# A change to a kernel

A Trainium2 kernel in Tile. Each change is traced through the code before it is run; then its result is given, and at the end why.

## The inputs

From the reference program:

~~~python
D_MODEL = 1024
BATCH = 1
SEQ = 512
DEPTH = 2
HEAD_DIM = 64
GMLP_WIDTH = D_MODEL // 4
GMLP_GROUPS = GMLP_WIDTH // HEAD_DIM
GMLP_CHUNK = 128
DSA_WIDTH = 3 * D_MODEL // 8
DSA_HEADS = DSA_WIDTH // HEAD_DIM
DSA_PATTERNS = ((128, 1), (512, 4), (2048, 16))
DSA_BLOCK = 64
GDN_WIDTH = D_MODEL - GMLP_WIDTH - DSA_WIDTH
GDN_HEADS = GDN_WIDTH // HEAD_DIM
GDN_CONV = 5
GDN_CHUNK = 64
ROT_DIM = HEAD_DIM // 4
ROPE_THETA = 500000.0
N_EXPERTS = 16
D_EXPERT = D_MODEL
EC_CAPACITY = 2
PLE_DIM = 256
NORM_EPS = 1e-6
MASK_VALUE = -1e30
IN_SPLITS = (GMLP_WIDTH, GMLP_WIDTH, DSA_WIDTH, DSA_WIDTH, DSA_WIDTH,
             3 * GDN_WIDTH, GDN_WIDTH, 2 * GDN_HEADS, 2 * GDN_HEADS)
IN_WIDTH = sum(IN_SPLITS)
MIX_WIDTH = GMLP_WIDTH + DSA_WIDTH + GDN_WIDTH
kernel_name = 'hybrid_bidir_encoder_block'
F32 = jnp.float32
~~~

The reference program's inputs, by name, type and shape:

~~~text
x: float32 [1, 512, 1024]
p: float32 [2, 1, 512, 256]
positions: int32 [1, 512]
g_mix: float32 [2, 1024]
w_in: float32 [2, 1024, 3224]
ln_v_g: float32 [2, 4, 64]
ln_v_b: float32 [2, 4, 64]
w_s: float32 [2, 4, 128, 128]
b_s: float32 [2, 4, 128]
q_norm_g: float32 [2, 64]
k_norm_g: float32 [2, 64]
conv_w: float32 [2, 5, 1152]
a_log: float32 [2, 2, 6]
dt_bias: float32 [2, 2, 6]
o_norm_g: float32 [2, 64]
w_out: float32 [2, 1024, 1024]
g_ffn: float32 [2, 1024]
w_router: float32 [2, 1024, 16]
w_e_gate: float32 [2, 16, 1024, 1024]
w_e_up: float32 [2, 16, 1024, 1024]
w_e_down: float32 [2, 16, 1024, 1024]
w_ple: float32 [2, 256, 1024]
g_ple: float32 [2, 1024]
g_ple_gate: float32 [2, 1024]
w_ple_gate: float32 [2, 1024, 1024]
~~~

## The kernel

This version passes the check below. Parts that the changes do not touch are left out, as marked.

~~~python
import math
from collections import deque
from contextlib import ExitStack
from itertools import chain
import numpy as np
import concourse.bass as bass
import concourse.tile as tile
from concourse import mybir
F32 = mybir.dt.float32
F32R = mybir.dt.float32r
I32 = mybir.dt.int32
AF = mybir.ActivationFunctionType
ALU = mybir.AluOpType
AX = mybir.AxisListType
PSUM = bass.MemoryType.PSUM
DRAM = bass.MemoryType.DRAM
D = 1024
S = 512
DEPTH = 2
NT = S // 128
KD = D // 128
# ... lines 22 to 24 left out
NE = 16
CAP = 64
C = 32
NCH = S // C
EPS = 1e-6
THETA = 500000.0
# ... lines 31 to 39 stand in the diff
    r = np.arange(128)
    same = (r[:, None] // C) == (r[None, :] // C)
    loc = r % C
    b = np.arange(C)
    parts = {}
    parts["ident"] = np.eye(128)
    parts["iota"] = np.broadcast_to(np.arange(1, CAP + 1)[None, :], (128, CAP))
    parts["mgt"] = same & (r[:, None] > r[None, :])
    parts["mlt"] = same & (r[:, None] < r[None, :])
# ... lines 49 to 65 stand in the diff
        (np.float32(THETA) ** (-np.arange(8, dtype=np.float32) * np.float32(2.0) / np.float32(16)))[None, :], (128, 8))
    parts["upto"] = r[:, None] <= r[None, :]
    parts["ones"] = np.ones((128, 128))
    off, cols = {}, []
    o = 0
    for k, v in parts.items():
        v = np.asarray(v, np.float32).reshape(128, -1)
        off[k] = (o, v.shape[1])
        cols.append(v)
        o += v.shape[1]
    d = np.abs(r[:, None] - (np.arange(S + 384)[None, :] - 384))
    cnt = (d <= 64).astype(np.int64) + ((d % 4 == 0) & (d <= 256)) + (d % 16 == 0)
    am = np.where(cnt > 0, np.log(np.maximum(cnt, 1)), -1e30).astype(np.float32)
    return np.ascontiguousarray(np.concatenate(cols, 1)), off, am
# ... lines 80 to 90 stand in the diff
    def __init__(self, ctx, tc, A, out, dbg=None, layers=DEPTH, stop=None):
        self.ctx, self.tc, self.nc, self.A, self.out = ctx, tc, tc.nc, A, out
        self.dbg = dbg or {}
        self.layers = layers
        self.stop = stop
        self.halves = None
        self.cp = ctx.enter_context(tc.tile_pool(name="const", bufs=1))
        self.ps = ctx.enter_context(tc.tile_pool(name="ps", bufs=1, space=PSUM))
    def mark(self, label):
        pass
    def tap(self, name, ap):
        if name in self.dbg:
            self.nc.sync.dma_start(self.dbg[name], ap)
    def pb(self, shape, name, dtype=F32):
        return self.ps.tile(shape, dtype, tag="b", name=name, bufs=2)
    def pc(self, shape, name, dtype=F32):
        return self.ps.tile(shape, dtype, tag="c", name=name, bufs=2)
    def pg(self, shape, name, dtype=F32):
        return self.ps.tile(shape, dtype, tag="g", name=name, bufs=4)
    def slot(self, name):
        return self.cp.tile([128, 2048], F32, tag="slot", name=name, bufs=SLOTS)
    def gslot(self, name):
        return self.cp.tile([128, 2048], F32, tag="gslot", name=name, bufs=2)
# ... lines 114 to 121 left out
    def small(self, shape, name, bufs=1):
        return self.sm.tile(shape, F32, tag="s_" + name, name=name, bufs=bufs)
    def cst(self, name):
        o, n = COFF[name]
        return self.const[:, o:o + n] if o < CKEEP else self.mconst[:, o - CKEEP:o - CKEEP + n]
    def ppar(self, l, name):
        o, n = PP[name]
        return self.pp[:, l, o:o + n]
# ... lines 130 to 136 left out
        v.tensor_scalar(x, ss, scale, eps, op0=ALU.mult, op1=ALU.add)
# ... lines 138 to 140 left out
        for _ in range(3):
# ... lines 142 to 149 left out
        v.tensor_scalar(x, ss, scale, eps, op0=ALU.mult, op1=ALU.add)
# ... lines 151 to 153 left out
        for _ in range(3):
# ... lines 155 to 157 left out
        nc, cp, A = self.nc, self.cp, self.A
        self.const = cp.tile([128, CKEEP], F32, name="cst")
        self.ident = self.cst("ident")
# ... lines 161 to 168 left out
        nc, A = self.nc, self.A
# ... lines 170 to 184 left out
        pi = self.cp.tile([128, NT], I32, name="pos_i")
# ... lines 186 to 215 left out
    def split(self, hi, lo, src, scale=1.0):
        self.nc.scalar.activation(rr_(hi), src, AF.Copy, scale=scale)
# ... lines 218 to 222 left out
        ts = slice(t * 128, (t + 1) * 128)
        for half in range(2):
# ... lines 225 to 229 left out
    def wtile(self, src, cols, nk=KD):
        tv = self.slot("w")[:, :nk * cols].rearrange("p (k n) -> p k n", k=nk)
        self.nc.sync.dma_start(tv, src.rearrange("(k p) n -> p k n", p=128))
        return tv
    def wplan(self, specs):
        self.wq, self.wraw = list(specs), []
        self.wload()
    def wload(self, small=False):
        if self.wq:
            src, cols, nk = self.wq.pop(0)
            if small:
                kp = nk // 4
                raw = [self.t(1 + i % 2, [128, kp, cols], "wraw") for i in range(4)]
                for i in range(4):
                    self.nc.sync.dma_start(raw[i], src[i * kp * 128:(i + 1) * kp * 128, :]
                                           .rearrange("(k p) n -> p k n", p=128))
                self.wraw.append((raw, cols, nk))
            else:
                self.wraw.append(([self.wtile(src, cols, nk)], cols, nk))
    def wnext(self, ahead=True, small=False, gain=None, pieces=1, dve=0):
        raw, cols, nk = self.wraw.pop(0)
        n = nk * cols
        if n <= 1024:
            both = self.slot("whl")
            hi, lo = (both[:, i * 1024:i * 1024 + n] for i in range(2))
        else:
            hi, lo = self.slot("whi")[:, :n], self.slot("wlo")[:, :n]
        hi, lo = (a.rearrange("p (k n) -> p k n", k=nk) for a in (hi, lo))
        kp = nk // len(raw)
        for i, w in enumerate(raw):
            ks = slice(i * kp, (i + 1) * kp)
            step = max(kp // pieces, 1)
            for j, k in enumerate(range(0, kp, step)):
                ks = slice(i * kp + k, i * kp + k + step)
                wk = w[:, k:k + step]
                if gain is not None:
                    self.nc.gpsimd.tensor_tensor(wk, wk, gain[:, ks, None].to_broadcast([128, step, cols]), op=ALU.mult)
                self.nc.scalar.activation(rr_(hi[:, ks, :]), wk, AF.Copy)
                e = self.nc.vector if dve and j % dve == dve - 1 else self.nc.gpsimd
                e.tensor_tensor(rr_(lo[:, ks, :]), wk, hi[:, ks, :], op=ALU.subtract)
# ... lines 270 to 275 stand in the diff
        pe.matmul(p, lh, rl, start=False, stop=False)
        pe.matmul(p, ll, rh, start=False, stop=last)
    def proj_tok(self, w, t, name):
        cols = sum(hi.shape[2] for hi, _ in w)
        p = self.pb([128, cols], name)
# ... lines 281 to 286 left out
    def proj_cols(self, p, w, t, ks, k0=0):
        ts = slice(t * 128, (t + 1) * 128)
        for k in ks:
            self.mm3(p, rr_(self.xh[k // 4][:, k % 4, ts]), rr_(self.xl[k // 4][:, k % 4, ts]),
                     w[0][:, k - k0, :], w[1][:, k - k0, :], k == 0, k == KD - 1)
    def mixer(self, l):
        nc, tc, A = self.nc, self.tc, self.A
        with tc.tile_pool(name=f"mix{l}", bufs=1, reuse_waits="tile") as mp:
# ... lines 295 to 297 left out
            self.p2 = lambda shape, name: mp.tile(shape, F32, tag="p2", name=name, bufs=2)
# ... lines 299 to 321 left out
            tv = lambda name: self.slot(name).rearrange("p (k n) -> p k n", k=4)
# ... lines 323 to 334 left out
            wq = self.wnext(ahead=False)
            next(qkv, None)
            self.gdn_inv(l)
            self.gmlp_out(l)
            if l == 0:
                self.trig()
# ... lines 341 to 353 stand in the diff
        def piece(gen):
            nonlocal last
            with ExitStack() as st:
                if last is not None:
                    st.enter_context(self.tc.issue_after(last))
                r = next(gen, None)
# ... lines 360 to 366 left out
    def interleave(self, lead, fill):
        piece, owed = self.in_order(), 0.0
        for _ in range(INIT):
            piece(fill)
        while True:
            r = piece(lead)
            if r is None:
                return
            owed += r
            while owed > OWED:
                r = piece(fill)
                if r is None:
                    break
                owed -= r
# ... lines 381 to 383 left out
        v, act, pe, pool_e = nc.vector, nc.scalar, nc.tensor, nc.gpsimd
        at = [self.slot("att") for _ in range(3)]
# ... lines 386 to 396 left out
        gT = self.small([128, 2], "gT")
        pool_e.tensor_scalar(gT[:, 0:1], self.ppar(l, "qk_g")[:, 0:1], 0.125, None, op0=ALU.mult)
        pool_e.tensor_copy(gT[:, 1:2], self.ppar(l, "qk_g")[:, 1:2])
# ... lines 400 to 439 left out
        self.wload(small=True)
# ... lines 441 to 445 left out
        nc, A = self.nc, self.A
        v, act, pe, pool_e = nc.vector, nc.scalar, nc.tensor, nc.gpsimd
# ... lines 448 to 477 left out
    def gmlp_out(self, l):
# ... lines 479 to 484 left out
        for j in range(2):
# ... lines 486 to 494 left out
            for t in range(NT):
                pe.transpose(pt[:, t, :], ya[:, t, :], self.ident)
            self.split(self.yTa[0][:, j, :], self.yTa[1][:, j, :], pt.rearrange("p t c -> p (t c)"), 0.5)
    def attn_v(self, l, wv):
        self.mark("attn_v")
        for t in range(NT):
            p = self.pb([128, 384], "vp")
# ... lines 502 to 512 stand in the diff
        yb = [self.slot("yTb")[:, :3 * S].rearrange("p (j n) -> p j n", j=3) for _ in range(2)]
        self.yTb = yb
        PTs = {}
        def first(j, t):
            ps = [self.pb([128, S], "sc") for _ in range(2)]
            for half in range(2):
                cs = slice(half * S // 2, (half + 1) * S // 2)
# ... lines 520 to 523 left out
        def softmax(p, t):
# ... lines 525 to 530 left out
            act.activation(P, P, AF.Exp, bias=mx, accum_out=sm_)
            v.reciprocal(sm_, sm_)
            v.tensor_scalar(P, P, sm_, None, op0=ALU.mult)
            return P
        def second(j, t, hp, P):
# ... lines 536 to 542 stand in the diff
            po = self.pc([128, 128], "po")
            for kt in range(NT):
                for hp in range(2):
                    pe.matmul(po[64 * hp:64 * hp + 64, :], self.vat[j][:, kt, hp * 64:hp * 64 + 64],
                              PTs[j, t, hp][:, kt, :], start=(kt == 0), stop=(kt == NT - 1))
            ts = slice(t * 128, (t + 1) * 128)
            self.split(yb[0][:, j, ts], yb[1][:, j, ts], po)
        units = [(j, t) for j in range(3) for t in range(NT)]
        Ps = {}
        for i in range(len(units) + 2):
            self.mark("core")
# ... lines 554 to 568 stand in the diff
        v, act, pe, pool_e = nc.vector, nc.scalar, nc.tensor, nc.gpsimd
        og = self.small([128, 64], "og")
        self.row(og, l, "o_g")
        ad = self.small([128, 2, 12], "ad")
        o = PR["a_log"][0]
        nc.scalar.dma_start(ad, A["pr"][l:l + 1, o:o + 24].to_broadcast([128, 24]))
        gate = self.gate = self.one([128, NT, 384], "gate")
# ... lines 576 to 607 left out
        v.scalar_tensor_tensor(g, u, -1.0, bc12(ea), op0=ALU.mult, op1=ALU.mult)
        self.tap("g", g)
        self.tap("beta", beta)
        gs = self.small([128, 2, NT, 6], "gs")
# ... lines 612 to 642 stand in the diff
        v, act, pe, pool_e = nc.vector, nc.scalar, nc.tensor, nc.gpsimd
        KQT = self.KQT = self.one([128, 3, NCH, 64], "KQT")
# ... lines 645 to 651 stand in the diff
            wts = ahead or self.wnext()
            for b in blocks:
                self.mark("qkv")
                part, j = divmod(b, 3)
# ... lines 656 to 661 left out
                raw = self.t(1, [128, S + 4], "raw")
# ... lines 663 to 696 left out
                if b == 6:
                    self.qk_norms(pss, ktok)
                    ahead = self.wnext()
# ... lines 700 to 705 left out
    def qk_norms(self, pss, ktok):
        self.mark("qkv")
        v, pool_e = self.nc.vector, self.nc.gpsimd
        rk = self.rk = self.small([128, NT, 12], "rk")
        nk = self.nk = self.small([128, NT, 6], "nk")
        f = lambda a: a.rearrange("p t g -> p (t g)")
        ssx = self.rsqrt(f(rk), f(pss), 48, 1.0, 4 * EPS)
        v.tensor_tensor(nk, ssx.rearrange("p (t g) -> p t g", t=NT)[:, :, 0:6], rk[:, :, 0:6], op=ALU.mult)
        br = self.br = self.small([128, 2, 32], "br")
        v.memset(br[:, :, 24:32], 0.0)
        for dr in range(2):
# ... lines 717 to 728 stand in the diff
        KQT, g, rk = self.KQT, self.g, self.rk
        AT = self.AT = self.gslot("AT").rearrange("p (d m b) -> p d m b", d=2, m=32)
        pool_e.memset(AT[:, :, 24:32, :], 0.0)
# ... lines 732 to 737 stand in the diff
            for dr in range(2):
                pool_e.tensor_tensor(GC[:, dr], g[:, t, 6 * dr:6 * dr + 6, None].to_broadcast([128, 6, 32]),
                                cm[:, dr, None, :].to_broadcast([128, 6, 32]), op=ALU.mult)
            pD = self.pg([128, 2, 6, 32], "pD")
            for dr in range(2):
                pe.matmul(pD[:, dr], self.cst("mgt") if dr == 0 else self.cst("mlt"), GC[:, dr],
# ... lines 744 to 749 left out
            for hp in range(2):
                pG = self.pg([128, 3, 2, 32], "pG")
                lanes = slice(64 * hp, 64 * hp + 64)
                for j in range(3):
                    for c in range(4):
                        n = 4 * t + c
                        ko = 32 * (n % 2)
                        rhs = KQT[lanes, j, n, :].rearrange("p (two s) -> p two s", two=2)
                        if n % 2:
                            rhs = rhs[:, ::-1, :]
                        pe.matmul(pG[32 * c:32 * c + 32, j], KQT[lanes, j, n, ko:ko + 32], rhs, start=True, stop=True)
                for dr in range(2):
                    Eh = E[:, dr].rearrange("p (j two) b -> p j two b", two=2)[:, :, hp, :]
# ... lines 763 to 768 stand in the diff
        v, act, pe, pool_e = nc.vector, nc.scalar, nc.tensor, nc.gpsimd
        br, AT = self.br, self.AT
        brT = self.small([128, 2, 32], "brT")
        v.transpose(brT, br)
        v.tensor_scalar(brT, brT, -1.0, None, op0=ALU.mult)
        X = self.gslot("X").rearrange("p (c i j) -> p c i j", c=2, i=32)
        for dr in range(2):
# ... lines 776 to 786 left out
    def gdn_inv_T(self, l):
        self.mark("invT")
        v, pe, br, X = self.nc.vector, self.nc.tensor, self.br, self.X
        XT = self.XT = self.gslot("XT").rearrange("p (d m b) -> p d m b", d=2, m=32)
        for dr in range(2):
            Xd = X[:, dr] if dr == 0 else X[:, dr].rearrange("p i j -> p j i")
            v.transpose(XT[:, dr].rearrange("p m t -> p t m"), Xd)
        v.tensor_tensor(XT[:, :, 0:24], XT[:, :, 0:24], br[:, :, 0:24, None].to_broadcast([128, 2, 24, 32]), op=ALU.mult)
# ... lines 795 to 840 stand in the diff
                    pool_e.tensor_tensor(St1, St, DC[:, n, :, :, None].to_broadcast([128, 2, 3, 64]), op=ALU.mult)
# ... lines 842 to 873 stand in the diff
        v, act, pe = nc.vector, nc.scalar, nc.tensor
        o_sum = self.o_sum
        so = self.small([128, NT, 6], "so")
        ro_ = self.small([128, NT, 6], "ro_")
        self.yTc = [self.slot("yTc")[:, :3 * S].rearrange("p (j n) -> p j n", j=3) for _ in range(2)]
        rq = self.rk[:, :, 6:12]
        for t in range(NT):
            sq = self.t(1, [128, 6, 64], "sqo")
            act.activation(sq.rearrange("p h d -> p (h d)"), o_sum[:, t, :], AF.Square)
            v.tensor_reduce(so[:, t, :], sq, axis=AX.X, op=ALU.add)
        v.tensor_tensor(so, so, rq, op=ALU.mult)
        v.tensor_tensor(so, so, rq, op=ALU.mult)
        f = lambda a: a.rearrange("p t g -> p (t g)")
# ... lines 887 to 892 stand in the diff
            pt = self.pc([128, 3, 128], "ycp")
            for j in range(3):
                pe.transpose(pt[:, j, :], o_sum[:, t, j * 128:(j + 1) * 128], self.ident)
            ts = slice(t * 128, (t + 1) * 128)
            self.split(self.yTc[0][:, :, ts], self.yTc[1][:, :, ts], pt)
    def w_out_first(self, l):
        self.new_x()
        self.load_x(range(NT))
        for c0, cols in WO_COLS:
            wh, wl = self.wnext()
            for t in range(NT):
                self.mark("w_out1")
                p = self.pb([128, cols], "op")
                ts = slice(t * 128, (t + 1) * 128)
                for k in range(5):
# ... lines 908 to 910 left out
                    y, kk = (self.yTa, k) if k < 2 else (self.yTb, k - 2)
# ... lines 912 to 915 left out
    def w_out_last(self, l):
        self.mark("w_out2")
        w = self.wo2
        for t in range(NT):
            for half in range(2):
                p = self.pb([128, 512], "op")
                ts = slice(t * 128, (t + 1) * 128)
                for k in range(3):
                    self.mm3(p, rr_(self.yTc[0][:, k, ts]), rr_(self.yTc[1][:, k, ts]), w[half][0][:, k, :],
                             w[half][1][:, k, :], k == 0, k == 2)
                xv = self.x(t)[:, half * 512:half * 512 + 512]
                self.nc.vector.tensor_tensor(xv, p, xv, op=ALU.add)
            if "x_mix" in self.dbg:
                self.nc.sync.dma_start(self.dbg["x_mix"][:, t, :], self.x(t))
    def moe(self, l):
        nc, tc, A = self.nc, self.tc, self.A
# ... lines 932 to 947 stand in the diff
        rs = ep.tile([128, NT], F32, name="rs")
        mc = ep.tile([128, 256], F32, tag="OT", name="mc", bufs=3)
        nc.scalar.dma_start(mc, A["cst"][:, CROUTE:])
        mcr = ep.tile([128, 256], F32R, tag="OT", name="mcr", bufs=3)
        pool_e.tensor_copy(mcr, mc)
# ... lines 953 to 959 left out
        for t in range(NT):
            ts, c1 = slice(t * 128, (t + 1) * 128), slice(t, t + 1)
            act.activation(rr_(hl[:, t, :]), self.x(t), AF.Square, accum_out=ss[:, c1])
            self.rsqrt1(rs[:, c1], ss[:, c1], 1.0 / D, EPS)
            for half in range(2):
                p = self.pc([128, 4, 128], "nt")
                for k in range(4):
                    kk = half * 4 + k
# ... lines 968 to 986 left out
        wk = ep.tile([64, S // 2], F32, tag="OT", name="topk", bufs=3)
# ... lines 988 to 997 left out
        v.tensor_reduce(thr, rev, axis=AX.X, op=ALU.min)
# ... lines 999 to 1008 left out
        pe.matmul(pr, upto, rr_(ge), start=True, stop=False)
# ... lines 1010 to 1015 left out
        slots = ep.tile([128, 2, NT, NE], F32, tag="OT", name="slots", bufs=3)
# ... lines 1017 to 1048 left out
        self.xe, self.OT, self.gsl = {}, {}, {}
        def gather(qd):
            self.mark("gather")
            OH = ep.tile([128, NT, 4, CAP], F32, tag="OH", name="OH", bufs=1)
            for t in range(NT):
                v.tensor_tensor(rr_(OH[:, t]), iota[:, None, :].to_broadcast([128, 4, CAP]),
                                rank[:, t, 4 * qd:4 * qd + 4, None].to_broadcast([128, 4, CAP]), op=ALU.is_equal)
            OHf = rr_(OH.rearrange("p t e s -> p t (e s)"))
            xe = self.gslot("xe").rearrange("p (k n) -> p k n", k=KD)
            for pi in (0, 1):
                self.xe[2 * qd + pi] = xe[:, :, 128 * pi:128 * pi + 128]
            for kp in range(4):
# ... lines 1061 to 1071 stand in the diff
                v.tensor_copy(rr_(affr[:, :, :, 0]), aff)
                v.tensor_tensor(rr_(affr[:, :, :, 1]), aff, affr[:, :, :, 0], op=ALU.subtract)
                v.tensor_copy(rr_(rsr[:, :, 0]), rs)
                v.tensor_tensor(rr_(rsr[:, :, 1]), rs, rsr[:, :, 0], op=ALU.subtract)
            for pi in (2 * qd, 2 * qd + 1):
                s0 = 128 * (pi % 2)
# ... lines 1078 to 1080 left out
                OT = ep.tile([128, NT, 128], F32, tag="OT", name="OT", bufs=3)
# ... lines 1082 to 1090 left out
                gsl = ep.tile([128, 4], F32, tag="gsl", name="gsl", bufs=4)
                v.tensor_reduce(gsl[0:64, 0:1], pgs[0:64, 0:2], axis=AX.X, op=ALU.add)
                v.tensor_reduce(gsl[64:128, 0:1], pgs[64:128, 2:4], axis=AX.X, op=ALU.add)
                v.tensor_reduce(gsl[:, 3:4], pgs[:, 4:6], axis=AX.X, op=ALU.add)
# ... lines 1095 to 1101 stand in the diff
                ring.remove("slot")
# ... lines 1103 to 1122 stand in the diff
                self.mark("experts")
                wt = [etile(ws[ei][q * 256:(q + 1) * 256, :]) for ei in range(2)]
                for k in range(2):
                    kk = q * 2 + k
                    for nh in range(2):
                        for ei in range(2):
                            pe.matmul(pt[nh][64 * ei:64 * ei + 64, :], lhs[:, kk, 64 * ei:64 * ei + 64],
# ... lines 1130 to 1135 left out
        def scatter(pi, yh, yl):
            self.mark("scatter")
            OT = self.OT.pop(pi)
# ... lines 1139 to 1153 left out
        for pi in range(NE // 2):
# ... lines 1155 to 1171 left out
            sg = ep.tile([128, 1024], F32, tag="sg", name="sg", bufs=1)
# ... lines 1173 to 1176 left out
            pU = [self.pg([128, 512], "pUp") for _ in range(2)]
            run(gemm([A["w_e_up"][l, i] for i in es_], xe, pU))
            hid = ep.tile([128, 1024], F32, tag="hid", name="hid", bufs=1)
            hidT = ep.tile([128, KD, 128], F32, tag="hidT", name="hidT", bufs=2)
# ... lines 1181 to 1187 left out
            if pi == 5:
                for part in (hh, hl):
                    for t in range(NT):
                        pool_e.tensor_tensor(self.x(t), self.x(t), part[:, t, :], op=ALU.add)
            self.mark("experts")
            for nh in range(2):
# ... lines 1194 to 1200 stand in the diff
            pY = [self.pg([128, 512], "pY") for _ in range(2)]
            run(gemm([A["w_e_down"][l, i] for i in es_], hidT, pY))
            yh = ep.tile([128, 1024], F32, tag="yh", name="yh", bufs=1)
            yl = ep.tile([128, 1024], F32, tag="yl", name="yl", bufs=1)
            for nh in range(2):
                ns = slice(nh * 512, nh * 512 + 512)
# ... lines 1207 to 1219 left out
        OT = self.OT.pop(pi)
        yh = ep.tile([128, 1024], F32, tag="yh", name="yh", bufs=1)
        yl = ep.tile([128, 1024], F32, tag="yl", name="yl", bufs=1)
        for c in range(4):
            self.mark("experts")
            cs = slice(256 * c, 256 * c + 256)
            pY = self.pg([128, 256], "pY")
            for half in range(2):
                rows = slice(512 * half, 512 * half + 512)
# ... lines 1229 to 1235 stand in the diff
                        pe.matmul(pY[64 * ei:64 * ei + 64, :], hidT[:, 4 * half + k, 64 * ei:64 * ei + 64],
                                  wt[ei][:, k, :], start=(half + k == 0), stop=(half * k == 3))
            act.activation(rr_(yh[:, cs]), pY, AF.Copy, scale=gsl[:, 0:1])
            v.scalar_tensor_tensor(rr_(yl[:, cs]), pY, gsl[:, 0:1], yh[:, cs], op0=ALU.mult, op1=ALU.subtract)
            self.mark("scatter")
# ... lines 1241 to 1246 left out
                junk = ep.tile([128, 256], F32, tag="hid", name="junk", bufs=1)
# ... lines 1248 to 1260 left out
        v.tensor_reduce(ssum, sq2, axis=AX.X, op=ALU.add)
# ... lines 1262 to 1278 left out
                    th = ep.tile([128, 256], F32, tag="OT", name="th5", bufs=3)
# ... lines 1280 to 1302 left out
def layout(inp):
    f = {k: np.asarray(a) for k, a in inp.items()}
    L = DEPTH
    pp = np.concatenate([
        f["conv_w"].reshape(L, 5, 9, 128).transpose(3, 0, 2, 1).reshape(128, L, 45),
# ... lines 1308 to 1314 stand in the diff
    arrays = {
        "x": f["x"], "positions": f["positions"],
        "pT": f["p"][:, 0].transpose(0, 2, 1),
        "w_in": f["w_in"],
# ... lines 1319 to 1325 left out
def kernel(**inputs):
# ... lines 1327 to 1330 left out
    A = {k: nc.dram_tensor(f"in_{k}_dram", a.shape, mybir.dt.from_np(a.dtype), kind="ExternalInput").ap()
# ... lines 1332 to 1337 left out
~~~

## The check

Each version is built for the chip and then run in the instruction-level simulator with its race detector on. The run must end, and the outputs must be finite and agree with the reference within bounds. A version can fail by a data race, a semaphore race, a deadlock, NaN or inf, wrong values, a read of memory that it has not written, or a refusal by the build. The simulator fills memory that was never written with NaN and refuses most reads of bytes that still belong to an earlier tile. Tile gives a tile its slot at its first write; tiles of one tag take their slots in the order in which the code first writes them, while other ready work may be reordered; a deadlock over slots is found when the kernel is built.

## Change 1, to the kernel above

~~~diff
--- before.py
+++ after.py
@@ -31,9 +31,10 @@
 C_AU, C_BQ, C_CQ, C_GATE, C_A = 0, 512, 1664, 2816, 3200
 SLOTS = 12
 P1 = 4
+WX = 5
 OWED = 0.5
 INIT = 3
-FILLS = (1.9, 1.5, 1.1)
+FILLS = (0.5, 1.6, 0.6, 1.5)
 QKV_BLOCKS = ((4, 5), (2, 3), (0, 1), (6, 7), (8,))
 WO_COLS = ((0, 384), (384, 384), (768, 256))
 def shape_constants():
@@ -49,17 +50,11 @@
     parts["cmask"] = np.stack([loc[:, None] <= b[None, :], loc[:, None] >= b[None, :]], 1)
     parts["negm"] = np.stack([np.where(b[None, :] >= loc[:, None], 0.0, -30000.0),
                               np.where(b[None, :] <= loc[:, None], 0.0, -30000.0)], 1)
-    lane = np.arange(64)
-    eg = np.zeros((128, 2, 2, 2, 64))
+    parts["mle"] = same & (r[:, None] <= r[None, :])
+    parts["mge"] = same & (r[:, None] >= r[None, :])
     ci = np.zeros((128, 4, 64))
-    for half in range(2):
-        for par in range(2):
-            inc = (r // C) == (2 * half + par)
-            eg[:, half, 0, par] = inc[:, None] & (loc[:, None] <= lane[None, :] % C)
-            eg[:, half, 1, par] = inc[:, None] & (loc[:, None] >= lane[None, :] % C)
     for c in range(4):
         ci[:, c] = ((r // C) == c)[:, None]
-    parts["egm"] = eg
     parts["cim"] = ci
     parts["bones"] = np.stack([r < 64, r >= 64], 1)
     parts["invf"] = np.broadcast_to(
@@ -80,11 +75,14 @@
 CONST, COFF, AMASK = shape_constants()
 CROUTE = CONST.shape[1] - 256
 CKEEP = 128 + CAP
-PP = {"conv": (0, 45), "b_s": (45, 4), "qk_g": (49, 2), "g_ffn": (51, 8), "g_pg": (59, 8)}
-PPW = 67
+PP = {"conv": (0, 45), "b_s": (45, 4), "qk_g": (49, 2), "g_ffn": (51, 8), "g_pg": (59, 8), "g_exp": (67, 8)}
+PPW = 75
 PR = {"ln_g": (0, 256), "ln_b": (256, 256), "q_g": (512, 64), "k_g": (576, 64), "o_g": (640, 64),
       "a_log": (704, 12), "dt": (716, 12), "g_ple": (728, 1024), "g_mix": (1752, 1024)}
 PRW = 2776
+def every(n, kk):
+    o = 128 * n * (kk // n) + kk % n
+    return slice(o, o + 127 * n + 1, n)
 def rr_(ap):
     return ap.bitcast(F32R)
 class K:
@@ -270,6 +268,27 @@
         if ahead:
             self.wload(small)
         return rr_(hi), rr_(lo)
+    def wv_rows(self):
+        nc, parts = self.nc, []
+        for i in range(2):
+            raw, cols, nk = self.wraw.pop(0)
+            for w in raw:
+                pair = []
+                for _ in range(2):
+                    r = len(parts) * 2 + len(pair)
+                    if r == 15:
+                        tv = self.one([128, 384], "wv15")
+                    else:
+                        if r % 5 == 0:
+                            buf = self.slot("wv")
+                        tv = buf[:, 384 * (r % 5):384 * (r % 5) + 384]
+                    pair.append(tv)
+                nc.scalar.activation(rr_(pair[0]), w[:, 0], AF.Copy)
+                nc.gpsimd.tensor_tensor(rr_(pair[1]), w[:, 0], pair[0], op=ALU.subtract)
+                parts.append([rr_(a) for a in pair])
+            if i == 0:
+                self.wload(small=True)
+        return parts
     def mm3(self, p, lh, ll, rh, rl, first, last):
         pe = self.nc.tensor
         pe.matmul(p, lh, rh, start=first, stop=False)
@@ -341,13 +360,13 @@
             nc.scalar.dma_start(self.amask, A["amask"])
             self.attn_qk(l, wq)
             self.gdn_inv_T(l)
-            wv = [self.wnext(small=True), self.wnext()]
+            self.U1 = self.slot("U1")[:, :NT * 384].rearrange("p (t n) -> p t n", t=NT)
+            wv = self.wv_rows()
             other = chain(self.attn_v(l, wv), self.core(l), self.w_out_first(l))
-            self.interleave(self.gdn_scan(l), other)
+            self.interleave(chain(self.gdn_scan(l), self.gdn_out(l)), other)
             for _ in other:
                 pass
             self.wo2 = [self.wnext() for _ in range(2)]
-            self.gdn_out(l)
         self.w_out_last(l)
     def in_order(self):
         last = None
@@ -502,11 +521,15 @@
             for i in range(2):
                 self.mark("attn_v")
                 for k in (4 * i, 4 * i + 2):
-                    self.proj_cols(p, wv[i], t, range(k, k + 2), 4 * i)
+                    ts = slice(t * 128, (t + 1) * 128)
+                    for kk in (k, k + 1):
+                        self.mm3(p, rr_(self.xh[kk // 4][:, kk % 4, ts]), rr_(self.xl[kk // 4][:, kk % 4, ts]),
+                                 wv[kk][0], wv[kk][1], kk == 0, kk == KD - 1)
                     yield 1.0
                 self.qk_rest()
             for j in range(3):
                 self.nc.scalar.activation(self.vat[j][:, t, :], p[:, 128 * j:128 * j + 128], AF.Copy)
+        self.wload()
     def core(self, l):
         nc, mp = self.nc, self.mp
         v, act, pe = nc.vector, nc.scalar, nc.tensor
@@ -536,7 +559,7 @@
             pt = self.pc([128, NT, 128], "ptp")
             for kt in range(NT):
                 pe.transpose(pt[:, kt, :], P[:, kt * 128:(kt + 1) * 128], self.ident)
-            PT = self.p2([128, NT, 128], "PT")
+            PT = self.t(1 + hp, [128, NT, 128], "PT")
             act.activation(PT, pt, AF.Copy)
             PTs[j, t, hp] = PT
         def third(j, t):
@@ -554,15 +577,15 @@
             if i < len(units):
                 Ps[i] = first(*units[i])
                 yield 1.1
-            if 0 <= i - 2:
-                self.mark("core")
-                third(*units[i - 2])
-                yield 0.9
             if 0 <= i - 1 < len(units):
                 for hp in range(2):
                     self.mark("core")
                     second(*units[i - 1], hp, Ps[i - 1][hp])
                     yield 0.5
+            if 0 <= i - 2:
+                self.mark("core")
+                third(*units[i - 2])
+                yield 0.9
     def gate_decay(self, l):
         self.mark("gate")
         nc, A, mp = self.nc, self.A, self.mp
@@ -612,31 +635,24 @@
         v.tensor_copy(gs[:, 0], g[:, :, 0:6])
         for t in range(NT):
             v.tensor_copy(gs[:, 1, NT - 1 - t, :], g[:, t, 6:12])
-        egm = self.cst("egm").rearrange("p (h d e l) -> p h d e l", h=2, d=2, e=2)
         cim = self.cst("cim").rearrange("p (c l) -> p c l", c=4)
-        pe_all = self.pg([128, 240], "pexp")
-        pEG = pe_all[:, 0:96].rearrange("p (t c h) -> p t c h", t=NT, c=4)
-        pDC = pe_all[:, 96:192].rearrange("p (t c d j) -> p t c d j", t=NT, c=4, d=2)
-        pDD = pe_all[:, 192:240].rearrange("p (d t h) -> p d t h", d=2, t=NT)
-        for half in range(2):
-            for par in range(2):
-                cc = 2 * half + par
-                lanes = slice(64 * half, 64 * half + 64)
-                pe.matmul(pEG[lanes, :, cc, :], egm[:, half, 0, par, :], gs[:, 0], start=True, stop=True)
-                pe.matmul(pEG[lanes, :, 3 - cc, :], egm[:, half, 1, par, :], gs[:, 1], start=True, stop=True)
+        pe_all = self.pg([128, 192], "pexp")
+        pDC = pe_all[:, 0:96].rearrange("p (t c d j) -> p t c d j", t=NT, c=4, d=2)
+        pDD = pe_all[:, 96:192].rearrange("p (i d t h) -> p i d t h", i=2, d=2, t=NT)
         for c in range(4):
             for par in range(2):
                 lanes = slice(64 * par, 64 * par + 64)
                 for dr in range(2):
                     pe.matmul(pDC[lanes, :, 3 - c if dr else c, dr, :], cim[:, c, :], gs[:, dr, :, par::2],
                               start=True, stop=True)
-        pe.matmul(pDD[:, 0], self.cst("mgt"), g[:, :, 0:6], start=True, stop=True)
-        pe.matmul(pDD[:, 1], self.cst("mlt"), g[:, :, 6:12], start=True, stop=True)
-        ex = self.small([128, 240], "ex")
+        for i, masks in enumerate((("mgt", "mlt"), ("mle", "mge"))):
+            for dr in range(2):
+                pe.matmul(pDD[:, i, dr], self.cst(masks[dr]), g[:, :, 6 * dr:6 * dr + 6], start=True, stop=True)
+        ex = self.small([128, 192], "ex")
         act.activation(ex, pe_all, AF.Exp)
-        self.EG = ex[:, 0:96].rearrange("p (n j e) -> p n j e", j=3, e=2)
-        self.DC = ex[:, 96:192].rearrange("p (n d j) -> p n d j", d=2, j=3)
-        self.DD = ex[:, 192:240].rearrange("p (d t h) -> p d t h", d=2, t=NT)
+        self.DC = ex[:, 0:96].rearrange("p (n d j) -> p n d j", d=2, j=3)
+        self.DD, self.DE = (ex[:, 96 + 48 * i:144 + 48 * i].rearrange("p (d t h) -> p d t h", d=2, t=NT)
+                            for i in range(2))
         self.g, self.beta = g, beta
     def gdn_qkv(self, l):
         nc, A, mp = self.nc, self.A, self.mp
@@ -645,7 +661,7 @@
         conv = self.ppar(l, "conv").rearrange("p (b k) -> p b k", k=5)
         pss = self.pg([128, NT, 12], "pss")
         vtok = self.vtok = self.one([128, NT, 384], "vtok")
-        ktok = self.gslot("ktok")[:, :NT * 384].rearrange("p (t n) -> p t n", t=NT)
+        ktok = self.ktok = self.one([128, NT, 384], "ktok")
         bones = self.cst("bones")
         late, ahead = [], None
         for blocks in QKV_BLOCKS:
@@ -717,12 +733,11 @@
             v.tensor_tensor(br[:, dr, 0:24].rearrange("p (t h) -> p t h", t=NT), self.beta[:, :, 6 * dr:6 * dr + 6],
                             rk[:, :, 0:6], op=ALU.mult)
             v.tensor_tensor(self.DD[:, dr], self.DD[:, dr], rk[:, :, 0:6], op=ALU.mult)
-        self.kdec = [self.one([128, NT, 6, 64], f"kdec{dr}") for dr in range(2)]
+        self.kd1 = self.one([128, NT, 384], "kd1")
         for t in range(NT):
-            kt = ktok[:, t, :].rearrange("p (h d) -> p h d", h=6)
-            for dr in range(2):
-                pool_e.tensor_tensor(self.kdec[dr][:, t], kt, self.DD[:, dr, t, :, None].to_broadcast([128, 6, 64]),
-                                     op=ALU.mult)
+            heads = lambda a: a[:, t, :].rearrange("p (h d) -> p h d", h=6)
+            pool_e.tensor_tensor(heads(self.kd1), heads(ktok), self.DD[:, 1, t, :, None].to_broadcast([128, 6, 64]),
+                                 op=ALU.mult)
     def gdn_chunk(self, l):
         nc, mp = self.nc, self.mp
         v, act, pe, pool_e = nc.vector, nc.scalar, nc.tensor, nc.gpsimd
@@ -732,6 +747,8 @@
         QKm = self.QKm = self.one([128, 2, 24, 32], "QKm")
         cm = self.cst("cmask").rearrange("p (d b) -> p d b", d=2)
         ng = self.cst("negm").rearrange("p (d b) -> p d b", d=2)
+        cim = self.cst("cim").rearrange("p (c l) -> p c l", c=4)
+        KQ2 = self.KQ2 = self.one([128, 3, NCH, 64], "KQ2")
         for t in range(NT):
             self.mark("chunk")
             GC = self.t(1, [128, 2, 6, 32], "GC")
@@ -763,6 +780,18 @@
                     o = 6 * t + hp
                     v.tensor_tensor(AT[:, dr, o:o + 5:2, :], pG[:, :, 0, :], Eh, op=ALU.mult)
                     v.tensor_tensor(QKm[:, dr, o:o + 5:2, :], pG[:, :, 1, :], Eh, op=ALU.mult)
+            for m in range(2):
+                pT = self.pg([128, 2, 2, 3, 32], "pT")
+                for e in range(2):
+                    for par in range(2):
+                        pe.matmul(pT[64 * par:64 * par + 64, e], cim[:, 2 * m + e, :], GC[:, :, par::2, :],
+                                  start=True, stop=True)
+                ET = self.t(4, [128, 2, 2, 3, 32], "ET")
+                act.activation(ET, pT, AF.Exp)
+                qs = [a[:, :, 4 * t + 2 * m:4 * t + 2 * m + 2, :].rearrange("p j e s -> p j (e s)")
+                      .rearrange("p j (b s) -> p j b s", s=32)[:, :, 1:3, :] for a in (KQT, KQ2)]
+                for dr in (1, 0):
+                    pool_e.tensor_tensor(qs[dr], qs[0], ET[:, :, dr].rearrange("p e j s -> p j e s"), op=ALU.mult)
     def gdn_inv(self, l):
         self.mark("inv")
         nc, mp = self.nc, self.mp
@@ -795,46 +824,75 @@
     def gdn_scan(self, l):
         nc, mp = self.nc, self.mp
         v, act, pe, pool_e = nc.vector, nc.scalar, nc.tensor, nc.gpsimd
-        KQT, XT, QKm, kdec, vtok, EG, DC = self.KQT, self.XT, self.QKm, self.kdec, self.vtok, self.EG, self.DC
-        o_sum = self.o_sum = self.gslot("o_sum")[:, :NT * 384].rearrange("p (t n) -> p t n", t=NT)
-        fl = lambda a: a.rearrange("p h d -> p (h d)")
-        St, St1 = None, None
+        XT, QKm, vtok, ktok, DC = self.XT, self.QKm, self.vtok, self.ktok, self.DC
+        KQ, kd = [self.KQT, self.KQ2], [ktok, self.kd1]
+        o1 = self.gslot("o1")[:, :NT * 384].rearrange("p (t n) -> p t n", t=NT)
+        U = [vtok, self.U1]
+        heads = lambda a: a.rearrange("p (h d) -> p h d", h=6)
+        lanes = [slice(64 * par, 64 * par + 64) for par in range(2)]
+        rows = [slice(32 * c, 32 * c + 32) for c in range(4)]
         quad = ((0, 0), (1, 1), (0, 1), (1, 0))
+        def prepare(tl):
+            self.mark("scan")
+            ps = [self.pg([128, 6, 64], "pU") for _ in range(2)]
+            xws = []
+            for dr, p in enumerate(ps):
+                x = XT[:, dr, 6 * tl:6 * tl + 6, :]
+                xw = self.p2([128, 6, 32], "xw")
+                pool_e.tensor_tensor(xw, x, self.DE[:, dr, tl, :, None].to_broadcast([128, 6, 32]), op=ALU.mult)
+                xws.append(xw)
+                for h in range(6):
+                    for r in rows:
+                        pe.matmul(p[r, h, :], x[r, h, :], vtok[r, tl, h * 64:(h + 1) * 64], start=True, stop=True)
+            for dr, p in enumerate(ps):
+                act.activation(heads(U[dr][:, tl, :]), p, AF.Copy)
+            yield
+            self.mark("scan")
+            for dr, xw in enumerate(xws):
+                ps = [self.pg([128, 2, 3, 32], "pW") for _ in range(2)]
+                for i in range(2):
+                    for j in range(3):
+                        for par, e in quad:
+                            h = 2 * j + par
+                            r = rows[2 * i + e]
+                            pe.matmul(ps[e][lanes[par], i, j, :], ktok[r, tl, h * 64:(h + 1) * 64], xw[r, h, :],
+                                      start=True, stop=True)
+                for e, p in enumerate(ps):
+                    act.activation(KQ[dr][:, :, 4 * tl + e:4 * tl + 4:2, 32 * e:32 * e + 32],
+                                   p.rearrange("p i j s -> p j i s"), AF.Copy, scale=-1.0)
+            pool_e.tensor_tensor(heads(ktok[:, tl, :]), heads(ktok[:, tl, :]),
+                                 self.DD[:, 0, tl, :, None].to_broadcast([128, 6, 64]), op=ALU.mult)
+            yield
+        for tl in (0, NT - 1):
+            for _ in prepare(tl):
+                yield FILLS[0]
+        ahead = chain(*(prepare(tl) for tl in range(1, NT - 1)))
+        St = None
         for n in range(NCH):
             self.mark("scan")
+            if n == NCH // 2:
+                self.o_sum = self.gslot("o_sum")[:, :NT * 384].rearrange("p (t n) -> p t n", t=NT)
             c = n % 4
             cur = ((0, n, c, n // 4), (1, NCH - 1 - n, 3 - c, NT - 1 - n // 4))
-            kl = [slice(32 * cc, 32 * cc + 32) for _, _, cc, _ in cur]
-            ql = [slice(32 * (cc ^ 1), 32 * (cc ^ 1) + 32) for _, _, cc, _ in cur]
-            rhs = [vtok[kl[0], cur[0][3], :], vtok[kl[1], cur[1][3], :]]
+            kl = [rows[cc] for _, _, cc, _ in cur]
+            ql = [rows[cc ^ 1] for _, _, cc, _ in cur]
+            u = [heads(U[dr][:, tl, :]) for dr, _, _, tl in cur]
+            pK = [self.pg([128, 3, 64], f"pK{par}") for par in range(2)]
+            vn = u
             if n:
-                pK = [self.pg([128, 3, 64], f"pK{par}") for par in range(2)]
                 for j in range(3):
                     for par, dr in quad:
-                        _, ch, cc, tl = cur[dr]
+                        _, ch, cc, _ = cur[dr]
                         o = 64 * (cc // 2)
-                        hp = slice(64 * par, 64 * par + 64)
-                        pe.matmul(pK[par][o:o + 64, j, :], KQT[hp, j, ch, :], St[hp, dr, j, :], start=True, stop=True)
-                tm = self.t(1, [128, 6, 64], "tm")
-                for par in range(2):
-                    v.tensor_tensor(tm.rearrange("p (j e) d -> p j e d", e=2)[:, :, par, :], pK[par],
-                                    EG[:, n, :, par, None].to_broadcast([128, 3, 64]), op=ALU.mult)
-                rr = self.t(2, [128, 384], "rr")
-                for dr, ch, cc, tl in cur:
-                    v.tensor_tensor(rr[kl[dr], :], vtok[kl[dr], tl, :], fl(tm[kl[dr]]), op=ALU.subtract)
-                rhs = [rr[kl[0], :], rr[kl[1], :]]
-                yield FILLS[0]
+                        pe.matmul(pK[par][o:o + 64, j, :], KQ[dr][lanes[par], j, ch, :], St[lanes[par], dr, j, :],
+                                  start=(j == 0), stop=True)
+                new = self.t(3, [128, 6, 64], "vn")
+                vn = [new, new]
+                for dr in range(2):
+                    for par in range(2):
+                        v.tensor_tensor(new[kl[dr], par::2, :], pK[par][kl[dr]], u[dr][kl[dr], par::2, :], op=ALU.add)
+                yield FILLS[1]
                 self.mark("scan")
-            pV = self.pg([128, 6, 64], "pV")
-            for h in range(6):
-                for dr, ch, cc, tl in cur:
-                    pe.matmul(pV[kl[dr], h, :], XT[kl[dr], dr, 6 * tl + h, :],
-                              rhs[dr][:, h * 64:(h + 1) * 64], start=True, stop=True)
-            vn = self.t(3, [128, 6, 64], "vn")
-            for dr in range(2):
-                act.activation(vn[kl[dr]], pV[kl[dr]], AF.Copy)
-            yield FILLS[1]
-            self.mark("scan")
             if n < NCH - 1:
                 St1 = self.t(4, [128, 2, 3, 64], "St")
                 if n:
@@ -842,32 +900,31 @@
                 pS = [self.pg([128, 3, 64], f"pS{dr}") for dr in range(2)]
                 for j in range(3):
                     for par, dr in quad:
-                        _, ch, cc, tl = cur[dr]
-                        pe.matmul(pS[dr][64 * par:64 * par + 64, j, :], kdec[dr][kl[dr], tl, 2 * j + par, :],
-                                  vn[kl[dr], 2 * j + par, :], start=True, stop=True)
+                        tl, h = cur[dr][3], 2 * j + par
+                        pe.matmul(pS[dr][lanes[par], j, :], kd[dr][kl[dr], tl, h * 64:(h + 1) * 64],
+                                  vn[dr][kl[dr], h, :], start=True, stop=True)
                 for dr in range(2):
                     if n:
                         v.tensor_tensor(St1[:, dr], St1[:, dr], pS[dr], op=ALU.add)
                     else:
                         v.tensor_copy(St1[:, dr], pS[dr])
                 St = St1
-            pO = self.pg([128, 6, 64], "pO")
-            for h in range(6):
-                for dr, ch, cc, tl in cur:
-                    pe.matmul(pO[ql[dr], h, :], QKm[kl[dr], dr, 6 * tl + h, :], vn[kl[dr], h, :],
-                              start=True, stop=True)
-            tmp = self.t(2, [128, 384], "tmp") if n >= NCH // 2 else None
-            for dr, ch, cc, tl in cur:
-                od = o_sum[kl[dr], tl, :]
-                if n == 0:
-                    v.tensor_copy(od, fl(pO[ql[dr]]))
-                elif n < NCH // 2:
-                    v.tensor_tensor(od, fl(pO[ql[dr]]), fl(tm[ql[dr]]), op=ALU.add)
-                else:
-                    v.tensor_tensor(tmp[kl[dr], :], fl(pO[ql[dr]]), fl(tm[ql[dr]]), op=ALU.add)
-                    pool_e.tensor_tensor(od, tmp[kl[dr], :], od, op=ALU.add)
+            for j in range(3):
+                for par, dr in quad:
+                    tl, h = cur[dr][3], 2 * j + par
+                    pe.matmul(pK[par][ql[dr], j, :], QKm[kl[dr], dr, 6 * tl + h, :], vn[dr][kl[dr], h, :],
+                              start=(n == 0 and j == 0), stop=True)
+            for par in range(2):
+                for dr, _, _, tl in cur:
+                    o = heads(o1[:, tl, :])[ql[dr], par::2, :]
+                    if n < NCH // 2:
+                        act.activation(o, pK[par][ql[dr]], AF.Copy)
+                    else:
+                        v.tensor_tensor(heads(self.o_sum[:, tl, :])[kl[dr], par::2, :], pK[par][ql[dr]], o, op=ALU.add)
             yield FILLS[2]
-        self.tap("o_sum", o_sum)
+            if next(ahead, 0) is None:
+                yield FILLS[0]
+        self.tap("o_sum", self.o_sum)
     def gdn_out(self, l):
         self.mark("gdn_out")
         nc, mp = self.nc, self.mp
@@ -887,6 +944,8 @@
         self.rsqrt(f(ro_), f(so), 24, 1.0 / (64 * 64), EPS)
         v.scalar_tensor_tensor(ro_, ro_, 1.0 / 16, rq, op0=ALU.mult, op1=ALU.mult)
         for t in range(NT):
+            yield FILLS[3]
+            self.mark("gdn_out")
             ot = o_sum[:, t, :].rearrange("p (h d) -> p h d", h=6)
             v.tensor_tensor(ot, ot, ro_[:, t, :, None].to_broadcast([128, 6, 64]), op=ALU.mult)
             v.tensor_tensor(o_sum[:, t, :], o_sum[:, t, :], self.gate[:, t, :], op=ALU.mult)
@@ -932,16 +991,16 @@
         v, act, pe, pool_e = nc.vector, nc.scalar, nc.tensor, nc.gpsimd
         self.mark("router")
         ep = self.sm = self.ctx2.enter_context(tc.tile_pool(name=f"moe{l}", bufs=1, reuse_waits="tile"))
-        for tag, kb, bufs in (("wx", 8, 3), ("hid", 4, 1), ("hidT", 4, 2), ("yl", 4, 1), ("sg", 4, 1), ("yh", 4, 1)):
+        for tag, kb, bufs in (("wx", 8, WX), ("hid", 4, 1), ("hidT", 4, 2), ("yl", 4, 1), ("sg", 4, 1), ("yh", 4, 1)):
             for _ in range(bufs):
                 ep.tile([128, 256 * kb], F32, tag=tag, name="place", bufs=bufs)
         hh = ep.tile([128, NT, D], F32, tag="hh", name="hh")
         hl = ep.tile([128, NT, D], F32, tag="hl", name="hl")
         identr = ep.tile([128, 128], F32R, name="identr")
         pool_e.tensor_copy(identr, self.ident)
-        wr = ep.tile([128, KD, NE], F32, name="wr")
+        wr = ep.tile([128, KD, NE], F32, tag="OT", name="wr", bufs=3)
         nc.scalar.dma_start(wr, A["w_router"][l].rearrange("(k p) n -> p k n", p=128))
-        gT = self.ppar(l, "g_ffn")
+        gT, gE = self.ppar(l, "g_ffn"), self.ppar(l, "g_exp")
         pool_e.tensor_tensor(wr, wr, gT[:, :, None].to_broadcast([128, KD, NE]), op=ALU.mult)
         xT = [self.slot("xT").rearrange("p (k n) -> p k n", k=4) for _ in range(2)]
         ss = ep.tile([128, NT], F32, name="ss")
@@ -1061,11 +1120,11 @@
                 self.mark("gather")
                 for kk in (2 * kp, 2 * kp + 1):
                     p = self.pb([128, 4 * CAP], "xep")
-                    ks = slice(kk * 128, (kk + 1) * 128)
+                    ks = every(2, kk)
                     for t in range(NT):
                         pe.matmul(p, rr_(hh[:, t, ks]), OHf[:, t, :], start=(t == 0), stop=False)
                         pe.matmul(p, rr_(hl[:, t, ks]), OHf[:, t, :], start=False, stop=(t == NT - 1))
-                    act.activation(xe[:, kk, :], p, AF.Copy, scale=gT[:, kk:kk + 1])
+                    act.activation(xe[:, kk, :], p, AF.Copy, scale=gE[:, kk:kk + 1])
                 yield
             self.mark("gather")
             if qd == 0:
@@ -1095,7 +1154,7 @@
                 v.tensor_scalar(gsl[:, 1:2], gsl[:, 3:4], 0.5, None, op0=ALU.mult)
                 v.tensor_tensor(gsl[:, 2:3], gsl[:, 1:2], gsl[:, 3:4], op=ALU.mult)
                 self.OT[pi], self.gsl[pi] = OT, gsl
-        ring = deque(["wx"] * 3 + [(("hid", 1), ("hidT", 2)), (("hidT", 2), ("yl", 1)), (("sg", 1), ("yh", 1)), "gslot"]
+        ring = deque(["wx"] * WX + [(("hid", 1), ("hidT", 2)), (("hidT", 2), ("yl", 1)), (("sg", 1), ("yh", 1)), "gslot"]
                      + ["slot"] * SLOTS)
         def taken(n, back=False):
             for _ in range(n):
@@ -1103,20 +1162,18 @@
                 if back:
                     ring.append("slot")
         def etile(src):
+            src = src.rearrange("(p k) n -> p k n", k=2)
             tag = ring.popleft()
             if tag in ("slot", "wx"):
                 ring.append(tag)
             if isinstance(tag, tuple):
                 tv = [ep.tile([128, D], F32, tag=name, name="wy", bufs=bufs) for name, bufs in tag]
                 for k in range(2):
-                    nc.sync.dma_start(tv[k], src[128 * k:128 * k + 128, :])
+                    nc.sync.dma_start(tv[k], src[:, k, :])
                 return tv
-            if tag == "slot":
-                tv = self.wtile(src, D, nk=2)
-            else:
-                tv = (self.gslot("wz") if tag == "gslot" else
-                      ep.tile([128, 2 * D], F32, tag="wx", name="wx", bufs=3)).rearrange("p (k n) -> p k n", k=2)
-                nc.sync.dma_start(tv, src.rearrange("(k p) n -> p k n", p=128))
+            tv = (self.slot("w") if tag == "slot" else self.gslot("wz") if tag == "gslot" else
+                  ep.tile([128, 2 * D], F32, tag="wx", name="wx", bufs=WX)).rearrange("p (k n) -> p k n", k=2)
+            nc.sync.dma_start(tv, src)
             return [tv[:, k, :] for k in range(2)]
         def gemm(ws, lhs, pt):
             for q in range(4):
@@ -1194,7 +1251,7 @@
                 p = self.pc([128, 4, 128], "htp")
                 for k in range(4):
                     kk = nh * 4 + k
-                    pe.transpose(p[:, k, :], hid[:, kk * 128:(kk + 1) * 128], self.ident)
+                    pe.transpose(p[:, k, :], hid[:, every(2 if pi < NE // 2 - 1 else 4, kk)], self.ident)
                 act.activation(hidT[:, nh * 4:nh * 4 + 4, :], p, AF.Copy)
             if pi == NE // 2 - 1:
                 break
@@ -1229,7 +1286,7 @@
                 wt = []
                 for ei in range(2):
                     w = self.half("wd")
-                    nc.sync.dma_start(w, A["w_e_down"][l, es_[ei]][rows, cs].rearrange("(k p) n -> p k n", p=128))
+                    nc.sync.dma_start(w, A["w_e_down"][l, es_[ei]][rows, cs].rearrange("(p k) n -> p k n", k=4))
                     wt.append(w)
                 for k in range(4):
                     for ei in range(2):
@@ -1308,7 +1365,8 @@
         f["b_s"].transpose(2, 0, 1),
         np.tile(np.stack([f["q_norm_g"], f["k_norm_g"]], 2), (1, 2, 1)).transpose(1, 0, 2),
         f["g_ffn"].reshape(L, 8, 128).transpose(2, 0, 1),
-        f["g_ple_gate"].reshape(L, 8, 128).transpose(2, 0, 1)], axis=2)
+        f["g_ple_gate"].reshape(L, 8, 128).transpose(2, 0, 1),
+        f["g_ffn"].reshape(L, 4, 128, 2).transpose(2, 0, 1, 3).reshape(128, L, 8)], axis=2)
     pr = np.concatenate([
         f["ln_v_g"].reshape(L, 256), f["ln_v_b"].reshape(L, 256), f["q_norm_g"], f["k_norm_g"], f["o_norm_g"],
         f["a_log"].reshape(L, 12), f["dt_bias"].reshape(L, 12), f["g_ple"], f["g_mix"]], axis=1)
~~~

### Trace

1. Hunks in order.
- Constants: `WX = 5`, four `FILLS`; `egm` out, `mle`/`mge` in; `g_exp` widens `pp` to 75; helper `every`.
- `wv_rows`: hi/lo rows in `slot` tiles plus `one` tile `wv15`; raw pieces on `self.t(1)`, `self.t(2)`.
- `mixer`: `U1` takes a `slot`; `gdn_out` joins the lead generator.
- `attn_v`: indexes `wv[kk]`; `wload()` at the end.
- `core`: `PT` moves from `p2` to `self.t(1 + hp)`; `third` moves after `second`.
- `gate_decay`: `pexp` is 192 wide; `DE` new.
- `gdn_qkv`, `qk_norms`: `ktok` and `kd1` are `one` tiles.
- `gdn_chunk`: `KQ2`, `pT` (tag `g`), `ET`.
- `gdn_scan`: `prepare`, `pU`, `pW`, `o1`; `pK` accumulates; `o_sum` created at n = 8.
- `gdn_out` yields.
- `moe`: `wx` 5 buffers, `wr` on tag `OT`, permuted expert rows; `layout` adds `g_exp`.

2. `every`: `every(2, 0)` is `slice(0, 255, 2)`, 128 elements; `every(2, 7)` has o = 769, end 1024, last index 1023. In `etile`, partition p of piece k holds row 256q + 2p + k, matching `every(2, 2q + k)`. `g_exp[p, 2q + k] = g_ffn[256q + 2p + k]`. `every(4, 7)` has o = 515, last index 1023, matching rows 512·half + 4p + k. The indices agree. The hi/lo gather now reads float32r `hh` with step 2 as stationary operand; the Trainium skill does not say whether that is restricted.

3. `wv_rows`: both entries are small loads (nk = 4, kp = 1), r runs 0..15, three slots of 5 × 384 = 1920 ≤ 2048 columns, r = 15 in `wv15`. `wload` calls were two before (one per `wnext`) and are two now.

4. `gate_decay`: every matmul into `pe_all` has `start=True` and nothing accumulates; 96 + 96 columns are all written before `Exp`. `pT` is 2·2·3·32 = 384 columns, all written over e and par.

5. Block scaling in `gdn_chunk`: two chunks form four 32-blocks; `1:3` picks the second block of the even chunk and the first of the odd one. By `ko = 32 * (n % 2)` these are the q halves. `dr = 1` runs first, writing `KQ2` from unscaled q, then `dr = 0` scales in place. `prepare` writes the k halves (`32 * e`) of both `KQ[dr]`. So `KQ2` is fully written per tile.

6. Order of `prepare`: tiles 0 and 3 first. `next(ahead, 0)` finishes tile 1 at n = 0, 1 and tile 2 at n = 2, 3; first use is n = 4. `U[0]` is `vtok` overwritten in place, after the matmuls of both directions. `ktok[:, tl]` is scaled after the `pW` matmuls. Closed.

7. `o1` coverage. Tile 0, forward writes rows `cc ^ 1` for n = 0..3: all four quadrants. Tile 3 likewise by the backward direction; tiles 1, 2 at n = 4..7. At n = 8 forward has tl = 2, cc = 0, reads `o1` rows 1, written by backward at chunk 8 (n = 7, cc = 0, ql = rows 1). The chunk matches. `o_sum` is covered for n = 8..15.

8. Written-bits of `pK`. For n ≥ 1, `start=(j == 0)` clears the bank on 64 partitions per direction (o = 0 and 64 differ as cc and 3 − cc lie in opposite halves); j = 1, 2 overwrite clear columns; the `QKm` matmuls add onto the `ql` quadrant. At n = 0, j = 0 starts each `ql` quadrant. By the written bits alone this is the idiom of the Trainium skill, "PSUM — Partial Sum Buffer".

9. Do two row tiles write one bank × quadrant? The quoted writers, n = 1, `cur` = (0, ch 1, cc 1), (1, ch 14, cc 2):
- State matmuls `pK[par][o:o + 64, j, :]` contract over `lanes[par]`: one row tile per bank.
- `QKm` matmuls: `pK[par][ql[dr], j, :]` with operands on `kl[dr]`. dr 0: rows 32–63, output quadrant 0; dr 1: rows 64–95, output quadrant 3. Both go into the same bank `pK[par]`, from different row tiles, on different quadrants.
The same page quotes AWS that different row tiles cannot access one bank at once, while the measured error is for one bank × quadrant. The removed `pV` and `pO` had this shape, and so do the new `pU` matmuls (row tile r to quadrant r); by the quadrant rule these are apart.

10. State matmul against `QKm` matmul in the same quadrant. `pK[0]` quadrant 0 is written from row tile 0–63, then from row tile 32–63. Is the second ordered after completion of the first? The `QKm` matmul reads `vn`, written by `v.tensor_tensor(new[...], pK[par][kl[dr]], ...)`, which reads the state matmuls' output for both par. That chain passes through semaphores, so it is ordered for n ≥ 1. At n = 0 each quadrant has one row tile.

11. `pW`: `ps[e][lanes[par], i, j, :]` with operands on `rows[2 * i + e]`. Bank `ps[0]`: i = 0 uses row tile 0–31, i = 1 uses row tile 64–95. Both write partitions `lanes[0]` and `lanes[1]` of the same bank, columns i·96 + j·32. The sequence at the turn: i = 0, j = 2 issues (par 0, e 0), (1, 1), (0, 1), (1, 0); i = 1, j = 0 issues (0, 0), (1, 1), (0, 1), (1, 0). So `ps[0][lanes[0]]` is written from row tile 0 and, four matmuls later, from row tile 64: same bank, same quadrants 0–1, 32 columns each. What orders them? They touch disjoint columns and share no data; no other engine reads `ps[e]` until the `act.activation` after both loops. Only TensorE queue order remains. The Trainium skill, "TensorE: Matmul & The Clock Gate", states that matmuls start and end in program order but that tiles on distinct row groups run concurrently, starting about 4 ns apart. The three matmuls between use rows 32, 32, 0; the last of these shares row tile 0 and is itself still writing `ps[0]` quadrants 2–3 as the row-64 matmul starts. Nothing makes the row-64 write wait for the end of the row-0 write on quadrants 0–1. The passing code kept one row tile per bank × quadrant (`pG` per `hp`, `pK` per `par`, `pS` per `dr`); `pW` splits four row tiles over only two banks. This is an unordered pair on every schedule, first met in `prepare(0)`.

12. Slots. `PT` now shares `t(1)`, `t(2)`: `second(u)` writes before `third(u − 1)` reads, so two `PT` live per tag, and `sqo` uses `t(1)` too; the buffer count of `self.t` is left out. `gslot` (2): `AT` and `X` are released before `XT` and `o1`; `o_sum` at n = 8 needs `XT` released, whose last read is `prepare(2)` at n = 3. Closed. Tag `g` (4): `pK` ×2 plus `pS` ×2, with `pK` freed in the same trip. Tag `OT` (3): `wr`, `mc`, `mcr`, later `topk`, `slots`, `OT` and `th5`; some of the lines that read them are left out.

13. Space. `wx` grows by 16 KiB, offset slightly by `wr`; the mixer gains `KQ2` (12 KiB) and `wv15`, loses `egm`. Totals cannot be formed from the printed lines.

14. Weighing. Indices and coverage close; by the page's `has_written` rule alone the written-bits do too. A refusal for space or slots would come first but is not shown by any printed line. The `pW` writes from row tiles 0/64 and 32/96 into one bank × quadrant have only queue order between them. Forecast: a PSUM bank conflict in `prepare`.

Verdict before the run: it fails with a data race (chance of passing: 42 in 100).

### Result

The version failed with a data race.

~~~text
PsumBankConflict: PSUM bank conflict (core 0): PE WRITE(pW_2291) and the earlier PE WRITE(pW_2291) both use PSUM bank 7, partitions 0-31, and nothing orders them: the earlier instruction is PE instruction #1141 and engine PE is only synchronized with PE instructions through #1064. PSUM collision: two Tensor Engine matmuls from different row tiles (stationary operands at SBUF partitions 0 and 64, tiling mode 32x64) write the same PSUM bank quadrant (partitions 0-63 and 0-63) without ordering. The PE array runs different row tiles of one tiling mode concurrently; on trn2 this is NRT error 1004 (PSUM_COLLISION) at 4 or more fp32 columns per matmul and silently wrong sums at 1-2 columns.
Prior Instruction I-2301 :  PE Matmult out=[dt.float32@pW_2291_set+64:[[192, 64], [1, 32]]] in=[dt.float32@xw_2237_set+128:[[192, 32], [1, 32]], dt.float32@ktok_717_set+256:[[1536, 32], [1, 64]]] start_tensor_calc=True stop_tensor_calc=True tile_size=(32, 64) tile_position=(0, 0) 
Current Instruction I-2305 :  PE Matmult out=[dt.float32@pW_2291_set+96:[[192, 64], [1, 32]]] in=[dt.float32@xw_2237_set+12288:[[192, 32], [1, 32]], dt.float32@ktok_717_set+98304:[[1536, 32], [1, 64]]] start_tensor_calc=True stop_tensor_calc=True tile_size=(32, 64) tile_position=(64, 0) 
~~~

## Why change 1 failed

Another version passed the same check. Against the failing version (the hunks that bear on the fault; 6 others are left out):

~~~diff
--- before.py
+++ after.py
@@ -848,18 +848,17 @@
                 act.activation(heads(U[dr][:, tl, :]), p, AF.Copy)
             yield
             self.mark("scan")
-            for dr, xw in enumerate(xws):
-                ps = [self.pg([128, 2, 3, 32], "pW") for _ in range(2)]
-                for i in range(2):
-                    for j in range(3):
-                        for par, e in quad:
-                            h = 2 * j + par
-                            r = rows[2 * i + e]
-                            pe.matmul(ps[e][lanes[par], i, j, :], ktok[r, tl, h * 64:(h + 1) * 64], xw[r, h, :],
+            ps = [self.pg([128, 2, 3, 32], "pW") for _ in rows]
+            for j in range(3):
+                for par in range(2):
+                    h = 2 * j + par
+                    for dr, xw in enumerate(xws):
+                        for c, r in enumerate(rows):
+                            pe.matmul(ps[c][lanes[par], dr, j, :], ktok[r, tl, h * 64:(h + 1) * 64], xw[r, h, :],
                                       start=True, stop=True)
-                for e, p in enumerate(ps):
-                    act.activation(KQ[dr][:, :, 4 * tl + e:4 * tl + 4:2, 32 * e:32 * e + 32],
-                                   p.rearrange("p i j s -> p j i s"), AF.Copy, scale=-1.0)
+            for c, p in enumerate(ps):
+                ko = 32 * (c % 2)
+                act.activation(KQ[:, :, :, 4 * tl + c, ko:ko + 32], p, AF.Copy, scale=-1.0)
             pool_e.tensor_tensor(heads(ktok[:, tl, :]), heads(ktok[:, tl, :]),
                                  self.DD[:, 0, tl, :, None].to_broadcast([128, 6, 64]), op=ALU.mult)
             yield
~~~

The fault is in `prepare`. Two `pW` tiles serve four row tiles: `ps[e][lanes[par], i, j, :]` takes its operands from `rows[2 * i + e]`.

I-2301 is tl = 0, i = 0, j = 2, par = 0: output +64, `xw` +128 = 4·32, row tile 0. I-2305, four matmuls later, is i = 1, j = 0, par = 0: output +96, `xw` +12288 = 64·192, `ktok` +98304 = 64·1536, row tile 64. Both write partitions 0–63 of bank 7. Between them TensorE waits for nothing that shows the first complete, so only queue order remains.

The rule stands in the message and in the Trainium skill, "PSUM — Partial Sum Buffer": two TensorE writes from different row tiles of one tiling mode into one bank × quadrant, without ordering, collide. That page's AWS quote is stricter and forbids the whole bank; its measurement and the message go by quadrant.

The repair allocates `pW` `for _ in rows` and writes `ps[c]` only from `rows[c]`. Each bank then has one row tile, which is a cure under either reading.

The hazard exists on a chip too: with 32 fp32 columns, above the threshold of 4, writes that overlap in time raise error 1004. This version was not run on a chip, so whether these two overlap there is not shown.

The trace in hindsight. Step 11 decided it, naming the exact pair: row tiles 0 and 64, four matmuls apart, in `prepare(0)`.

Step 12 is false in "last read is `prepare(2)` at n = 3". `XT` is read only before the first `yield`, at n = 2; the slot argument still holds.

The build succeeded, which settles the space and slot doubts of steps 12 and 13. The `pU` pattern of step 9 passes the checker; the chip is not run. Steps 7, 8 and 10 are not run for this version, which stopped before the scan loop.

The weight list behind nk = 4 in step 3 is left out, though the removed `proj_cols` call shows four row blocks per entry. Step 12 left the buffer count of `self.t` open, since its line is not printed.

To carry over. When new matmuls take operands from 32-partition slices, list for each PSUM tile and quadrant the operands' start partitions. Two different starts of one tiling mode in one quadrant with only queue order between them can collide even on disjoint columns, so give each row tile its own PSUM tile, or at least its own quadrants as `pU` does, or put a wait for the earlier matmul or an explicit drain between them.
